# A change to a kernel

A Trainium2 kernel in raw Bass. Each change is traced through the code before it is run; then its result is given, and at the end why.

## The inputs

From the reference program:

~~~python
D_MODEL = 1024
BATCH = 1
SEQ = 256
DEPTH = 1
DEC_BATCH = 8
DEC_SEQ = 8
PAST_LEN = 2048
PAGE_SIZE = 128
MIX_WIDTH = D_MODEL
ATTN_WIDTH = MIX_WIDTH // 2
CONV_CH = MIX_WIDTH - ATTN_WIDTH
N_HEADS = 8
HEAD_DIM = ATTN_WIDTH // N_HEADS
MOBA_BLOCK = 256
MOBA_TOPK = 3
Q_CHUNK = 32
CONV_K = 31
GN_GROUPS = 8
D_FF = ((8 * D_MODEL // 3 + 255) // 256) * 256
DEEPNORM_ALPHA = (2.0 * DEPTH) ** 0.25
DEEPNORM_BETA = (8.0 * DEPTH) ** -0.25
LN_EPS = 1e-5
NEG_INF = -1e30
kernel_name = 'hymba_moba_conformer_macaron_decoder_step'
_drawn_inputs = setup_inputs
def setup_inputs(seed: int = 0) -> dict:
    key = jax.random.key(seed)
    ks = jax.random.split(key, 32)
    n_pages = PAST_LEN // PAGE_SIZE
    n_pool = (DEC_BATCH * n_pages * 5) // 4
    f32 = jnp.float32
    def nrm(k, shape, s):
        return jax.random.normal(k, shape, f32) * s
    w_in = nrm(ks[8], (DEPTH, D_MODEL, 3 * ATTN_WIDTH + 2 * CONV_CH), D_MODEL ** -0.5)
    w_in = w_in.at[:, :, 2 * ATTN_WIDTH:3 * ATTN_WIDTH].multiply(DEEPNORM_BETA)
    page_table = jax.random.permutation(ks[5], n_pool)[:DEC_BATCH * n_pages].reshape(DEC_BATCH, n_pages).astype(jnp.int32)
    return {
        'x_prompt': nrm(ks[0], (BATCH, SEQ, D_MODEL), 1.0),
        'x_sample': nrm(ks[1], (DEC_BATCH, DEC_SEQ, D_MODEL), 1.0),
        'cache_k': nrm(ks[2], (DEPTH, n_pool, N_HEADS, PAGE_SIZE, HEAD_DIM), 1.0),
        'cache_v': nrm(ks[3], (DEPTH, n_pool, N_HEADS, PAGE_SIZE, HEAD_DIM), 1.0),
        'state_conv': nrm(ks[4], (DEPTH, DEC_BATCH, CONV_K - 1, CONV_CH), 1.0),
        'page_table': page_table,
        'c_prompt': nrm(ks[6], (BATCH, D_MODEL), 1.0),
        'c_sample': nrm(ks[7], (DEC_BATCH, D_MODEL), 1.0),
        'w_ada': nrm(ks[9], (DEPTH, D_MODEL, 9 * D_MODEL), D_MODEL ** -0.5),
        'b_ada': nrm(ks[10], (DEPTH, 9 * D_MODEL), 0.02),
        'ffn1_wg': nrm(ks[11], (DEPTH, D_MODEL, D_FF), D_MODEL ** -0.5),
        'ffn1_wu': nrm(ks[12], (DEPTH, D_MODEL, D_FF), D_MODEL ** -0.5),
        'ffn1_wd': nrm(ks[13], (DEPTH, D_FF, D_MODEL), D_FF ** -0.5 * DEEPNORM_BETA),
        'w_in': w_in,
        'w_dw': nrm(ks[14], (DEPTH, CONV_K, CONV_CH), CONV_K ** -0.5),
        'b_dw': nrm(ks[15], (DEPTH, CONV_CH), 0.02),
        'gn_g': 1.0 + nrm(ks[16], (DEPTH, CONV_CH), 0.05),
        'gn_b': nrm(ks[17], (DEPTH, CONV_CH), 0.02),
        'beta_attn': 1.0 + nrm(ks[18], (DEPTH, ATTN_WIDTH), 0.05),
        'beta_conv': 1.0 + nrm(ks[19], (DEPTH, CONV_CH), 0.05),
        'w_out': nrm(ks[20], (DEPTH, MIX_WIDTH, D_MODEL), MIX_WIDTH ** -0.5 * DEEPNORM_BETA),
        'ffn2_wg': nrm(ks[21], (DEPTH, D_MODEL, D_FF), D_MODEL ** -0.5),
        'ffn2_wu': nrm(ks[22], (DEPTH, D_MODEL, D_FF), D_MODEL ** -0.5),
        'ffn2_wd': nrm(ks[23], (DEPTH, D_FF, D_MODEL), D_FF ** -0.5 * DEEPNORM_BETA),
        'ln_g': 1.0 + nrm(ks[24], (DEPTH, 3, D_MODEL), 0.05),
        'ln_b': nrm(ks[25], (DEPTH, 3, D_MODEL), 0.02),
    }
def setup_inputs(seed=0):
    import zlib
    import numpy as np
    out = dict(_drawn_inputs(seed))
    spreads = {}
    factors = {'b_dw': 8.0, 'gn_g': 7.606, 'gn_b': 22.089, 'beta_attn': 64.0, 'beta_conv': 8.0}
    for name, (base, spread) in spreads.items():
        noise = np.random.default_rng([zlib.crc32(name.encode()), seed]).standard_normal(out[name].shape)
        drawn = base * np.exp(spread * noise) if base else spread * noise
        out[name] = __import__('jax').numpy.asarray(drawn.astype(out[name].dtype))
    for name, factor in factors.items():
        out[name] = (out[name] * factor).astype(out[name].dtype)
    return out
~~~

## The kernel

This version passes the check below. Parts that the changes do not touch are left out, as marked.

~~~python
from contextlib import ExitStack
import numpy as np
import concourse.bass as bass
from concourse import mybir
F32 = mybir.dt.float32
F32R = mybir.dt.float32r
I32 = mybir.dt.int32
U32 = mybir.dt.uint32
ALU = mybir.AluOpType
ACT = mybir.ActivationFunctionType
AX = mybir.AxisListType.X
AXY = mybir.AxisListType.XY
P = 128
D = 1024
NCH = D // P
# ... lines 16 to 35 left out
UC = 256
RING = 4
UMAX = NCH * UC
CB = ST + SEQ + DB * (ST + DT)
SB = ST + DT
QG = 32
# ... lines 42 to 52 left out
C_GOUT = C_GSUM + QG
C_EPSQ = C_GOUT + P
C_N = C_EPSQ + 1
def constants():
# ... lines 57 to 59 left out
    c[:, C_LN:C_LN + P] = 1.0 / D
# ... lines 61 to 64 left out
    for r in range(9):
        c[r::QG, C_SEL + r] = 1.0
# ... lines 67 to 81 left out
    for e in range(2):
        for r_ in range(2):
            at = C_TURN + QG * (2 * e + r_)
            c[:, at:at + QG] = ((h[:, None] == 2 * (col[None, :QG] // 8) + e) & (r[:, None] == r_) & (t[:, None] == col[None, :QG] % 8))
    c[:, C_GSUM:C_GSUM + 2] = (p[:, None] // 64 == np.arange(2)[None, :]) / 64.0
    c[:, C_GOUT:C_GOUT + P] = p[:, None] % QG == col[None, :] // 64
    return c
UP1, DN1, WIN, WOUT, UP2, DN2 = (0, 8, 22), (22, 30, 12), (34, 42, 10), (44, 50, 4), (48, 54, 22), (70, 76, 12)
ADA0 = 8
KVN, KV_RING = 64, 10
KV_LAST = (0, 1, 2, 3, 4, 5, 8, 9, 0, 1, 4, 5, 2, 3)
ACT_HIGH = (8 + 2, 8 + 5)
THIRD = 6
ADAN = 9 * D // UC
# ... lines 96 to 107 stand in the diff
STATE_AT = 4
TOKENS_AT = (6, 10, 12, 18)
QUERIES_AT = 17
# ... lines 111 to 141 left out
def slot_w(phase, u):
# ... lines 143 to 146 left out
    if phase[0] == UP2[0] and u < 2:
        return 1 + u
    return u % SLOTS
def slot_before(phase, u):
# ... lines 151 to 156 left out
    if phase[0] == UP2[0] and u < 4:
        return (WOUT[0] + 1, WOUT[0] + 2, WOUT[0] + 3, UP2[0])[u]
# ... lines 159 to 163 left out
def build(nc, i, o):
    es = ExitStack()
    with es:
        def sb(name, shape, dt=F32, stack=es):
            return stack.enter_context(nc.sbuf_tensor(name, shape, dt))
        def sem(name):
            return es.enter_context(nc.semaphore(name))
        bank = es.enter_context(nc.psum_tensor("bank", [P, 8, 512], F32))
# ... lines 172 to 180 left out
        adaT = sb("adaT", [P, 72, 9])
        raw = sb("raw", [P, RING, UMAX])
        with ExitStack() as scope:
            kT = sb("kT", [P, 2, UMAX], F32, scope)
            kvw = sb("kvw", [P, 2, UMAX], F32, scope)
            araw = sb("araw", [P, 2, UMAX], F32, scope)
# ... lines 187 to 190 left out
        par1 = sb("par1", [P, 120])
# ... lines 192 to 195 left out
        cT = sb("cT", [P, NCH, QG])
        pages = sb("pages", [1, DB * NPG], I32)
        tmp = sb("tmp", [P, 4, T])
        rows = sb("rows", [P, 2, UC])
# ... lines 200 to 210 left out
        with ExitStack() as scope:
# ... lines 212 to 216 left out
            qb = sb("qb", [P, DB, NH, QG], F32, scope)
            qo = sb("qo", [P, DB, NHP, QG], F32, scope)
# ... lines 219 to 245 left out
        grow, brow = raw[:, 0, 0:D], raw[:, 0, D:2 * D]
        grow_s, brow_s = raw[:, 1, 0:D // 2], raw[:, 1, D // 2:D]
        t_mean, t_sq, t_std, t_inv = (rows[:, 1, 4 * n:4 * n + 3] for n in range(4))
        gsam = rows[:, 0, :].rearrange("p (c k) -> p c k", c=NCC)
# ... lines 250 to 253 left out
        def landed(phase, u):
            return kvw[:, u, :] if phase is WOUT and u < 2 else raw[:, (phase[1] + u) % RING, :]
        def kv_raw(kvi):
# ... lines 257 to 259 left out
            return raw[:, k, :] if k < RING else (araw, kvw)[k // 2 - 2][:, k % 2, :]
# ... lines 261 to 267 left out
        ld_c, c_t, ld_ident = sem("ld_c"), sem("c_t"), sem("ld_ident")
        own_moved, gate_moved, third_prompt, third_sample = sem("own_moved"), sem("gate_moved"), sem("third_prompt"), sem("third_sample")
        ld_con, ld_par, ld_x, ld_pages, ld_state = sem("ld_con"), sem("ld_par"), sem("ld_x"), sem("ld_pages"), sem("ld_state")
        raw_in = [sem(f"raw_in{k}") for k in range(RING)]
        kv_in = [sem(f"kv_in{k}") for k in range(KV_RING)]
        w_hi, w_lo, w_used, ada_used = sem("w_hi"), sem("w_lo"), sem("w_used"), sem("ada_used")
        ada_in = [sem("ada_in0"), sem("ada_in1")]
        wo_in = [sem("wo_in0"), sem("wo_in1")]
        par_t, x_t, c_zero, c_silu, par_ready, x_in = (sem(n) for n in ("par_t", "x_t", "c_zero", "c_silu", "par_ready", "x_in"))
        ada_row, ada_t, ada_out = (sem(n) for n in ("ada_row", "ada_t", "ada_out"))
        m_ready, mh_ready, ml_ready, ax_ready, y_ready = (sem(n) for n in ("m_ready", "mh_ready", "ml_ready", "ax_ready", "y_ready"))
        shift_ready, xs_ready, mean_ready, yc_ready, sq_ready, sqsum_step, var_ready, std_ready, xn_ready, x_ready = (
            sem(n) for n in ("shift_ready", "xs_ready", "mean_ready", "yc_ready", "sq_ready", "sqsum_step", "var_ready", "std_ready",
                             "xn_ready", "x_ready"))
        rest_ready, dsq_ready, vd_ready, yd_ready, nr_ready, spread_mm, xd_ready = (
            sem(n) for n in ("rest_ready", "dsq_ready", "vd_ready", "yd_ready", "nr_ready", "spread_mm", "xd_ready"))
        g_ready = [sem("g_ready1"), sem("g_ready2")]
        silu_ready = [sem("silu_ready1"), sem("silu_ready2")]
        u_ready = [sem("u_ready1"), sem("u_ready2")]
        h_ready = [sem("h_ready1"), sem("h_ready2")]
        hh_ready = [sem("hh_ready1"), sem("hh_ready2")]
        hl_ready = [sem("hl_ready1"), sem("hl_ready2")]
        n_ready = sem("n_ready")
        dve_step, act_step, pool_step = sem("dve_step"), sem("act_step"), sem("pool_step")
        win_mm, sig_ready, glu_ready, u_out = (sem(n) for n in ("win_mm", "sig_ready", "glu_ready", "u_out"))
        tok_t, tok_out, st_t, st_in, gl_t, gl_out = (sem(n) for n in ("tok_t", "tok_out", "st_t", "st_in", "gl_t", "gl_out"))
        pad_ready, conv_ready = sem("pad_ready"), sem("conv_ready")
        ps_mm, ps_ready, pmax_ready, pexp, pp_ready, pp_t, pp_out, pv_mm, pv_out = (
            sem(n) for n in ("ps_mm", "ps_ready", "pmax_ready", "pexp", "pp_ready", "pp_t", "pp_out", "pv_mm", "pv_out"))
        q_zero, q_ready = sem("q_zero"), sem("q_ready")
        gs_copy, gsum_ready, gate_mm, nmax_ready, swap_mm, rsum_mm, ri_ready = (
            sem(n) for n in ("gs_copy", "gsum_ready", "gate_mm", "nmax_ready", "swap_mm", "rsum_mm", "ri_ready"))
        kt_ready, kt_low, kt_high, k_used, s_evac, own_ready, eb_ready, ex_ready, pt_ready, pt_evac, v_used, av_evac = (
            sem(n) for n in ("kt_ready", "kt_low", "kt_high", "k_used", "s_evac", "own_ready", "eb_ready", "ex_ready",
                             "pt_ready", "pt_evac", "v_used", "av_evac"))
        acc_ready, acc_evac, at_mm = sem("acc_ready"), sem("acc_evac"), sem("at_mm")
        conv_prompt, conv_sample = sem("conv_prompt"), sem("conv_sample")
        gm_mm, gc_ready, gq_ready, gv_mm, gs_ready, gx_ready, gy_ready = (
            sem(n) for n in ("gm_mm", "gc_ready", "gq_ready", "gv_mm", "gs_ready", "gx_ready", "gy_ready"))
        gr_ready, ge_mm = sem("gr_ready"), sem("ge_mm")
        ld_rows, centred = sem("ld_rows"), sem("centred")
        ysum_step = sem("ysum_step")
        mf_ready = sem("mf_ready")
        fold_step, fold_ready = sem("fold_step"), sem("fold_ready")
        out_t, out_row, stored = sem("out_t"), sem("out_row"), sem("stored")
        stored_early, stored_conv = sem("stored_early"), sem("stored_conv")
        N_EARLY = 2 + DB + 1
        X_AT = 1
        def mod_chunks(u):
            return range(u - 2, u) if u and u % 2 == 0 else ()
# ... lines 318 to 329 stand in the diff
            _, page = nc.values_load_multi_w_load_instructions(
                pages[0:1, NPG * b:NPG * b + NPG], engines=[engine], min_val=0, max_val=NPOOL - 1,
                skip_runtime_bounds_check_because="a page table holds indices into the pool, as the reference reads it")
            return page
        def load_pages(eng, cache, kvi, page, xs=range(4)):
            slot = kv_raw(kvi)
            for x in xs:
                src = i["cache_" + cache][0][bass.ds(page[2 * x], 1)]
# ... lines 338 to 343 left out
        def _(sp):
# ... lines 345 to 347 left out
            def load(phase, u, src, size, wait):
                if wait is not None:
                    sp.wait_ge(*wait)
                k = slot_of(phase, u)
                sp.dma_start(raw[:, k, 0:size].rearrange("p (k c) -> p k c", c=UC), src).then_inc(raw_in[k], 16)
            def w_free(phase, u, u_=RING):
                if phase is UP2 and u_ < 2:
                    return (v_used, 24 + 7 + u)
# ... lines 356 to 365 stand in the diff
                sp.dma_start(raw[:, u % RING, :].rearrange("p (k c) -> p k c", c=UC),
                             cols(i["w_ada"], slice(UC * ADA_ORDER[u], UC * ADA_ORDER[u] + UC))).then_inc(raw_in[u % RING], 16)
                if u == 1:
                    sp.dma_start(xrow[:, 0:2, :], i["x_prompt"][0].rearrange("(t p) f -> p t f", p=P)).then_inc(ld_x, 16)
                    sp.dma_start(xrow[0:NS, 2, :], i["x_sample"].rearrange("b t f -> (b t) f")).then_inc(ld_x, 16)
            def down_weights(ffn, u):
                w = i[f"ffn{ffn + 1}_wd"][0].rearrange("(k p) c -> p k c", p=P)
                nb, third = down_unit(u)
# ... lines 374 to 393 stand in the diff
            down_weights(0, 3)
            for u in range(0, DN1[2], 2):
                if u:
                    load_ada(down_ada(u), down_ada(u))
                for n in DN_LEAD[u // 2]:
                    down_weights(0, n)
            sp.dma_start(pages[:, :], i["page_table"].rearrange("b n -> (b n)").unsqueeze(0)).then_inc(ld_pages, 16)
            sp.dma_start(o["conv_sample_new"][0, :, 0:ST - DT, :], i["state_conv"][0, :, DT:ST, :]).then_inc(stored, 16)
            for u, b in enumerate(WIN_ORDER):
                load(WIN, u, cols(i["w_in"], slice(UC * b, UC * b + UC)), NCH * UC, w_free(WIN, u))
                if u == RING - 1:
                    sp.wait_ge(w_used, DN1[0] + DN1[2])
# ... lines 406 to 425 left out
            def load_wout_rows(u):
                sp.wait_ge(kt_ready, 2 * (24 + 7 + u))
                sp.dma_start(kvw[:, u, :].rearrange("p (k c) -> p k c", c=2 * UC),
                             cols(i["w_out"], slice(0, 2 * UC))[:, WOUT_ROWS[u]:WOUT_ROWS[u] + 4, :]).then_inc(wo_in[u], 16)
            for kvi in range(KVN):
# ... lines 431 to 436 left out
                if before is not None:
                    cache_b, jb, kb = kv_chunk(before)
                    sp.wait_ge(*((kt_ready, 2 * (8 * jb + kb + 1)) if cache_b == "k" else (v_used, 8 * jb + kb + 1)))
                elif kvi < RING:
                    sp.wait_ge(w_lo, WIN[0] + WIN[2] - RING + kvi + 1)
                elif kvi < 9:
# ... lines 443 to 452 left out
                    store_conv()
                if kvi == KVN - RING - 1:
                    load_wout_rows(0)
# ... lines 456 to 462 stand in the diff
            sp.wait_ge(w_lo, DN2[0] + 9)
            for dst, name in ((grow, "ln_g"), (brow, "ln_b")):
                sp.dma_start(dst, i[name][0, 2].unsqueeze(0).to_broadcast([P, D])).then_inc(ld_rows, 16)
            sp.wait_ge(w_lo, DN2[0] + 10)
            for dst, name in ((grow_s, "ln_g"), (brow_s, "ln_b")):
                for h in range(2):
                    sp.dma_start(dst[64 * h:64 * h + 64, :], i[name][0, 2, 512 * h:512 * h + 512].unsqueeze(0).to_broadcast([NS, D // 2])).then_inc(ld_rows, 16)
            for n, (tt, half) in enumerate(OUT_GROUPS):
                sp.wait_ge(out_row, n + 1)
                if tt < 2:
                    c = slice(512 * half, 512 * half + 512)
# ... lines 474 to 482 left out
        def _(pool):
            def y_sums(n):
                for q in range(1, 2 if n == 1 else 4):
# ... lines 486 to 488 left out
                    pool.tensor_tensor(tmp[:, 3, :], yT[:, 0, :] if q == 1 else tmp[:, 3, :], yT[:, q, :], ALU.add).then_inc(ysum_step, 1)
            def late_sum(n):
                pool.wait_ge(y_ready, 8 * n + 6)
                pool.wait_ge(shift_ready, n + 1)
                pool.tensor_tensor(tmp[:, 3, :], yT[:, 4, :], yT[:, 5, :], ALU.add).then_inc(ysum_step, 1)
            def square_sum(n, q):
# ... lines 495 to 497 left out
                pool.tensor_tensor(tmp[:, 2, :], tmp[:, 0, :] if q == 1 else tmp[:, 2, :], tmp[:, q % 2, :], ALU.add).then_inc(sqsum_step, 1)
# ... lines 499 to 510 left out
            for n, name in enumerate(("b_dw", "gn_g", "gn_b", "beta_attn", "beta_conv")):
# ... lines 512 to 514 left out
            pool.wait_ge(ada_out, FOLD)
            sc = adaT[:, :, :].rearrange("p (s k n) r -> p s k n r", s=3, k=3)[:, 1:3, 1]
            sh = adaT[:, :, :].rearrange("p (s k n) r -> p s k n r", s=3, k=3)[:, 1:3, 0]
# ... lines 518 to 526 left out
            pool.tensor_scalar(par1[:, 96:112], par1[:, 96:112], ALPHA, None, ALU.mult).then_inc(fold_ready, 1)
            norm(0)
            pool.wait_ge(w_used, DN1[0] + DN1[2])
# ... lines 530 to 536 left out
            for c in range(1, NCC):
# ... lines 538 to 543 left out
                for k in range(THIRD if c == 3 else 0, TAPS):
# ... lines 545 to 550 left out
                    if k:
                        pool.wait_ge(pool_step, steps)
                        last = k == TAPS - 1
                        pool.tensor_tensor(acc_c, acc_c, to, ALU.add).then_inc(conv_ready if last else pool_step, 1)
# ... lines 555 to 559 left out
        def _(act):
            def hi(phase, u, size=NCH * UC, more=0):
                k = (phase[1] + u) % RING
                if phase is WOUT and u < 2:
# ... lines 564 to 569 left out
                if phase is WIN and u == 0:
                    act.wait_ge(ada_used, ADAN)
                if phase is WOUT and u < 2:
                    act.wait_ge(k_used, 32)
                if phase is WOUT and u == 2:
# ... lines 575 to 582 left out
            act.activation(cT[:, :, 0:9].rearrange("p k r -> p r k"), bank[:, 0, 384:456].rearrange("p (r k) -> p r k", r=9), ACT.Silu).then_inc(c_silu, 1)
            def ada_rows(a, a_, b=4):
                act.wait_ge(ada_used, a + 1)
                if a_ >= 2:
                    act.wait_ge(ada_t, a - 1)
                act.copy(rows[:, a_ % 2, :], bank[:, b + a_ % 2, 0:UC]).then_inc(ada_row, 1)
# ... lines 589 to 592 left out
            for u in range(ADA0):
                ada_rows(u, u)
# ... lines 595 to 601 left out
                split_m(u)
            hi(UP1, 0)
            split_m(ADA0)
# ... lines 605 to 611 stand in the diff
                            hi(phase, n, more=2 * (pair - pair_))
                        else:
                            hi_down(down, n - phase[2])
                    for cc in range(2):
                        if cc == 0:
                            act.wait_ge(gr, pair + 1)
                        else:
                            act.wait_ge(w_used, phase[0] + 2 * pair + 1)
                        if pair_:
                            act.wait_ge(hr, 2 * pair + cc - 1)
# ... lines 622 to 629 stand in the diff
                        act.copy(hh[:, bass.ds(2 * pair + cc, 1), :].rearrange("p a t -> p (a t)"), tmp[:, 2 + cc, :]).then_inc(hhr, 1)
# ... lines 631 to 638 stand in the diff
                    act.wait_ge(yc_ready, 2 * n + q // 2 + 1)
                else:
                    act.wait_ge(y_ready, 8 * n + q + 1)
                if q >= 2:
                    act.wait_ge(sqsum_step, 5 * n + max(q - 2, 1))
# ... lines 644 to 651 stand in the diff
                        hi(nxt, u + SLOTS - phase[2])
                    if u == 7:
                        for q in range(4):
# ... lines 655 to 658 left out
            def next_x(n, q):
                at = 8 * n + q
                act.activation(xT[:, q, :], yT[:, q, :], ACT.Identity, scale=par1[:, 72 + at:73 + at], bias=par1[:, 96 + at:97 + at]).then_inc(x_ready, 1)
            def norm(n, first, meanwhile=lambda: None):
                act.wait_ge(ld_con, 16)
                act.activation(warm[:, :], con[:, C_EPS:C_EPS + 1], ACT.Sqrt)
                for q in range(first, NCH):
# ... lines 666 to 695 left out
            up(0, UP1, DN1)
            down(DN1, WIN, 0)
# ... lines 698 to 883 left out
            hi(UP2, 0)
            for q in range(4):
                square(1, q)
            hi(UP2, 1)
            norm(1, 4, lambda: hi(UP2, 2))
            up(1, UP2, DN2)
# ... lines 890 to 897 left out
        def _(dve):
            step = [0]
            def link(ins):
                ins.then_inc(dve_step, 1)
                step[0] = step[0] + 1
                dve.wait_ge(dve_step, step[0])
            def lo(phase, u, size=NCH * UC, more=0):
# ... lines 905 to 909 left out
            dve.memset(cT[:, :, :], 0.0).then_inc(c_zero, 1)
            dve.wait_ge(par_t, 1)
            dve.tensor_copy(par1[:, :], bank[:, 1, 0:120]).then_inc(par_ready, 1)
# ... lines 913 to 915 left out
            one = par1[:, 0:72].rearrange("p (a b n) -> p a b n", a=3, b=3)[:, :, 1, :]
            link(dve.tensor_scalar(one, one, 1.0, None, ALU.add))
            def ada_turn(a, a_, b=6):
                dve.wait_ge(ada_t, a + 1)
# ... lines 920 to 925 stand in the diff
            def samples(ap):
                return ap[:, SEQ:T].rearrange("p (b t) -> p b t", b=DB)
            def vec(sub, kind, n):
                return adaT[:, (3 * sub + kind) * NCH + n, :]
            def per_seq(v):
                return v[:, 1:9].unsqueeze(2).to_broadcast([P, DB, DT])
            def modulate(sub, n):
                x, y = xT[:, n, :], yT[:, n, :]
                sc, sh = vec(sub, 1, n), vec(sub, 0, n)
                dve.tensor_scalar(y[:, 0:SEQ], x[:, 0:SEQ], sc[:, 0:1], sh[:, 0:1], ALU.mult, ALU.add)
                link(dve.tensor_tensor(samples(y), samples(x), per_seq(sc), ALU.mult))
                dve.tensor_tensor(samples(y), samples(y), per_seq(sh), ALU.add).then_inc(m_ready, 1)
# ... lines 938 to 940 left out
            def add_residual(sub, n, src, ready):
                dve.wait_ge(*ready)
                g = vec(sub, 2, n)
                dve.scalar_tensor_tensor(yT[:, n, 0:SEQ], src[:, 0:SEQ], g[:, 0:1], xT[:, n, 0:SEQ], ALU.mult, ALU.add)
                link(dve.tensor_tensor(samples(yT[:, n, :]), samples(src), per_seq(g), ALU.mult))
# ... lines 946 to 952 stand in the diff
                            lo(phase, n, more=2 * (pair - pair_))
                        else:
# ... lines 955 to 970 stand in the diff
                        f = bass.ds(2 * pair + cc, 1)
                        dve.tensor_tensor(hl[:, f, :].rearrange("p a t -> p (a t)"), tmp[:, 2 + cc, :],
                                          hh[:, f, :].rearrange("p a t -> p (a t)").bitcast(F32), ALU.subtract).then_inc(hlr, 1)
                up_pairs(dve, body)
            def shift(n):
                sums = bank[:, NORM_BANKS[n][0]:NORM_BANKS[n][0] + 1, 0:T].to_broadcast([P, 2, T])
                dve.wait_ge(shift_ready, n + 1)
                for q in (0, 1):
                    y = yT[:, 2 * q:2 * q + 2, :]
                    dve.scalar_tensor_tensor(y, sums, -2.0, y, ALU.mult, ALU.add).then_inc(yc_ready, 1)
                for q in (2, 3):
                    x = xT[:, 2 * q:2 * q + 2, :]
                    dve.scalar_tensor_tensor(x, sums, -2.0, x, ALU.mult, ALU.add).then_inc(xs_ready, 1)
                dve.wait_ge(xs_ready, 2 * n + 2)
            def down(sub, phase, nxt, n0):
                dve.wait_ge(*((ax_ready, 1) if sub == 0 else (x_ready, 16)))
                for u in range(phase[2]):
# ... lines 988 to 990 left out
                        shift(sub)
                    if u + SLOTS < phase[2]:
# ... lines 993 to 1000 stand in the diff
                            add_residual(sub, n, bank[:, 4 + 2 * (nb % 2) + cc, :],
                                         (n_ready, n0 + nb + 1) if cc == 0 else (w_used, phase[0] + u + 1))
                            if nxt is not None and last and cc == 0:
                                lo(nxt, u + SLOTS - phase[2])
                            if nxt is None and last and cc == 0:
                                dve.wait_ge(ysum_step, 4 * sub + 4)
                                dve.wait_ge(y_ready, 8 * sub + 7)
                                dve.tensor_tensor(tmp[:, 3, :], tmp[:, 3, :], yT[:, 6, :], ALU.add).then_inc(ysum_step, 1)
                                dve.wait_ge(sqsum_step, 5 * sub + 5)
                                dve.wait_ge(sq_ready, 8 * sub + 7)
                                dve.tensor_tensor(tmp[:, 2, :], tmp[:, 2, :], tmp[:, 0, :], ALU.add).then_inc(sqsum_step, 1)
            def norm(n, after=lambda: None):
                d = bank[:, NORM_BANKS[n][1]:NORM_BANKS[n][1] + 1, 0:T].to_broadcast([P, 2, T])
# ... lines 1014 to 1027 left out
                def scale(q0, q1):
                    y = yT[:, q0:q1, :].rearrange("p c (g t) -> p c g t", g=2)
                    dve.wait_ge(yd_ready, 4 * n + q0 // 2 + 1)
                    dve.tensor_tensor(y, y, scales.unsqueeze(1).to_broadcast([P, q1 - q0, 2, NSPREAD]), ALU.mult).then_inc(xn_ready, q1 - q0)
                def samples_of(q0, q1):
# ... lines 1033 to 1036 left out
                    def rows_of(v):
                        return v[:, n, q0:q1, 1:9].unsqueeze(3).to_broadcast([P, n_q, DB, DT])
                    link(dve.tensor_tensor(sample_part(uT), sample_part(yT), rows_of(fold_g), ALU.mult))
                    dve.tensor_tensor(sample_part(uT), sample_part(uT), rows_of(fold_b), ALU.add).then_inc(m_ready, n_q)
# ... lines 1041 to 1054 left out
            for u in range(ADA0 + 1):
                if u >= 1:
                    ada_turn(u - 1, u - 1)
                if u == 2:
                    dve.wait_ge(x_in, 6)
                if mod_chunks(u):
                    dve.wait_ge(ada_out, u)
                for n in mod_chunks(u):
                    modulate(0, n)
                for n in mod_chunks(u):
                    low(n, n + 1)
# ... lines 1066 to 1072 stand in the diff
            norm(0, lambda: lo(WIN, 2))
            dve.wait_ge(ada_out, ADAN)
            half_gate(2)
            def conv_taps(c, first, last, on_prompt, on_sample):
                sum_c = yT[:, NCC + c, :]
                for k in range(first, last):
                    sam = cbuf[:, c, ST + SEQ:CB].rearrange("p (b k) -> p b k", b=DB)[:, :, k:k + DT]
                    w = dwT[:, NCC * k + c:NCC * k + c + 1]
                    if k == 0:
                        dve.wait_ge(x_ready, 8)
                        dve.tensor_scalar(sum_c[:, 0:SEQ], cbuf[:, c, k:k + SEQ], w, par2[:, c:c + 1], ALU.mult, ALU.add).then_inc(on_prompt, 1)
                        dve.tensor_scalar(samples(sum_c), sam, w, par2[:, c:c + 1], ALU.mult, ALU.add).then_inc(on_sample, 1)
                    else:
                        dve.wait_ge(on_prompt, k)
                        dve.scalar_tensor_tensor(sum_c[:, 0:SEQ], cbuf[:, c, k:k + SEQ], w, sum_c[:, 0:SEQ], ALU.mult, ALU.add).then_inc(on_prompt, 1)
                        dve.wait_ge(on_sample, k)
                        dve.scalar_tensor_tensor(samples(sum_c), sam, w, samples(sum_c), ALU.mult, ALU.add).then_inc(on_sample, 1)
            def first_taps(first, last):
                conv_taps(0, first, last, conv_prompt, conv_sample)
            def prompt_scores(h):
# ... lines 1093 to 1096 left out
                dve.scalar_tensor_tensor(sc, con[:, C_REL:C_REL + 384], 2.0 ** -(h + 1), bank[:, 6, 0:384], ALU.mult, ALU.add).then_inc(ps_ready, 1)
# ... lines 1098 to 1100 left out
            def prompt_probs(h):
                dve.wait_ge(pexp, h + 1)
                link(dve.reciprocal(pr[:, h % 3, :], pz[:, h % 3, :]))
                dve.tensor_scalar(ps_[:, h % 3, 0:P], ps_[:, h % 3, 0:P], pr[:, h % 3, 0:1], None, ALU.mult)
                dve.tensor_scalar(ps_[:, h % 3, P:3 * P], ps_[:, h % 3, P:3 * P], pr[:, h % 3, 1:2], None, ALU.mult).then_inc(pp_ready, 1)
            for u, b in enumerate(WIN_ORDER):
                for cc in range(2):
# ... lines 1108 to 1125 left out
                    if head_scored(slot - 1) is not None:
                        prompt_probs(head_scored(slot - 1))
                    if head_scored(slot) is not None:
                        prompt_scores(head_scored(slot))
            def score_chunk(j, g):
# ... lines 1131 to 1140 left out
                dve.scalar_tensor_tensor(sc, con[:, C_POS:C_POS + 512], con[:, C_M:C_M + 1], sbk, ALU.mult, ALU.add).then_inc(s_evac, 1)
# ... lines 1142 to 1252 left out
            for u in range(WOUT[2]):
# ... lines 1254 to 1256 left out
                for cc in range(2):
                    n = 2 * u + cc
                    add_residual(1, n, bank[:, 2 * (u % 2) + cc, :], (n_ready, 4 + u + 1) if cc == 0 else (w_used, WOUT[0] + u + 1))
                    if n == 3:
                        for q in (2, 3):
                            dve.wait_ge(ysum_step, 4 + q - 1)
                            dve.wait_ge(y_ready, 8 + q + 1)
                            dve.tensor_tensor(tmp[:, 3, :], tmp[:, 3, :], yT[:, q, :], ALU.add).then_inc(ysum_step, 1)
# ... lines 1265 to 1270 left out
            def centre_rows(n):
# ... lines 1272 to 1275 left out
                c = slice(512 * half, 512 * half + 512)
                dve.scalar_tensor_tensor(yrow[:, tt, c], bank[:, OUT_BANKS[n], :], t_mean[:, tt:tt + 1], grow[:, c] if tt < 2 else grow_s,
                                         ALU.subtract, ALU.mult).then_inc(centred, 1)
            def scale_rows(n):
                tt, half = OUT_GROUPS[n]
                dve.wait_ge(centred, n + 1)
                c = slice(512 * half, 512 * half + 512)
                dve.scalar_tensor_tensor(yrow[:, tt, c], yrow[:, tt, c], t_inv[:, tt:tt + 1], brow[:, c] if tt < 2 else brow_s,
                                         ALU.mult, ALU.add).then_inc(out_row, 1)
            dve.wait_ge(rest_ready, 3)
            link(dve.tensor_copy(t_mean, bank[:, 0:3, 0]))
            link(dve.tensor_tensor(t_sq, t_mean, t_mean, ALU.mult))
# ... lines 1288 to 1291 left out
            link(dve.reciprocal(t_inv, t_std))
# ... lines 1293 to 1297 left out
        def _(pe):
# ... lines 1299 to 1317 left out
            def ada_turn(a, a_, b=6):
                pe.wait_ge(ada_row, a + 1)
                if a_ >= 2:
                    pe.wait_ge(ada_out, a - 1)
                for cc in range(2):
                    ins = pe.matmul(bank[:, b + a_ % 2, 9 * cc:9 * cc + 9], rows[:, a_ % 2, P * cc:P * cc + P], con[:, C_SEL:C_SEL + 9],
                                    start=True, stop=True)
                ins.then_inc(ada_t, 1)
            def ada_product(a, a_, src, arrived, b=4):
                pe.wait_ge(*arrived)
                if a_ >= 2:
                    pe.wait_ge(ada_row, a - 1)
                for kk in range(NCH):
# ... lines 1331 to 1338 stand in the diff
            pe.wait_ge(c_silu, 1)
            for u in range(ADA0):
                ada_product(u, u, raw[:, u % RING, :], (raw_in[u % RING], 16 * (u // RING + 1)))
                if u == 1:
                    turn_params()
                if u >= 1:
                    ada_turn(u - 1, u - 1)
                if u == X_AT:
                    turn_x()
                if 3 <= u < ADA0 - 1:
                    keep_clock_early(6)
            ada_turn(ADA0 - 1, ADA0 - 1)
            keep_clock_early(6)
            def product(b, slot, cc, parts, start=True, stop=True, ready=None):
                for n, (kk, h_, l_) in enumerate(parts):
                    if ready is not None:
                        ready(n)
                    c = slice(UC * kk + P * cc, UC * kk + P * cc + P)
# ... lines 1357 to 1360 left out
            def products(targets, parts, ready, start=True, stop=True):
                for n, (kk, h_, l_) in enumerate(parts):
                    ready(n)
                    for b, slot, cc, done in targets:
                        c = slice(UC * kk + P * cc, UC * kk + P * cc + P)
# ... lines 1366 to 1371 left out
            def modulated_products(targets, mh0, ml0):
                def high(q):
                    pe.wait_ge(mh_ready, mh0 + q + 1)
                    for b, slot, cc, done in targets:
                        c = slice(UC * q + P * cc, UC * q + P * cc + P)
                        pe.matmul(bank[:, b, 0:T], wh(slot)[:, c], mh[:, q, :], start=q == 0, stop=False)
                        pe.matmul(bank[:, b, 0:T], wl(slot)[:, c], mh[:, q, :], start=False, stop=False)
                def rest(q, target):
                    b, slot, cc, done = target
                    c = slice(UC * q + P * cc, UC * q + P * cc + P)
                    return pe.matmul(bank[:, b, 0:T], wh(slot)[:, c], ml[:, q, :], start=False, stop=q == NCH - 1)
                for p in range(NCH // 2):
# ... lines 1384 to 1390 left out
                pe.wait_ge(ml_ready, ml0 + NCH)
                for target in targets:
                    rest(NCH - 2, target)
                    rest(NCH - 1, target).then_inc(target[3], 1)
            def first_unit(slot, done, w0, ml0):
                pe.wait_ge(w_hi, w0 + 1)
                for q in range(NCH):
                    pe.wait_ge(ml_ready, ml0 + q + 1)
                    for cc in range(2):
                        c = slice(UC * q + P * cc, UC * q + P * cc + P)
# ... lines 1401 to 1403 left out
                for q in range(NCH):
                    for cc in range(2):
                        c = slice(UC * q + P * cc, UC * q + P * cc + P)
                        ins = pe.matmul(bank[:, cc, 0:T], wl(slot)[:, c], mh[:, q, :], start=False, stop=q == NCH - 1)
                        if q == NCH - 1:
                            ins.then_inc(done[cc], 1)
            def m_parts(order):
# ... lines 1411 to 1417 stand in the diff
                                           24, ml0)
                        return
                    for x in range(2):
                        u, u_ = 2 * pair + x, 2 * pair_ + x
                        if pair_ == 0 and x == 0:
                            first_unit(slot_w(phase, u_), (gr, w_used), phase[0], ml0)
                        pe.wait_ge(w_lo, phase[0] + u + 1)
                        for cc in range(2):
                            if pair_:
                                pe.wait_ge((sr, hr)[x], 2 * pair + cc - 1)
# ... lines 1428 to 1440 stand in the diff
                pe.matmul(bank[:, NORM_BANKS[n][0], 0:T], lnones, tmp[:, 3, :], start=True, stop=True).then_inc(shift_ready, 1)
            def down(ffn, phase, n0):
                hlr = hl_ready[ffn]
                if ffn == 0:
                    pe.wait_ge(silu_ready[0], NF)
# ... lines 1446 to 1454 stand in the diff
                    for cc in range(2):
                        if nb >= 2 and third == 0:
                            pe.wait_ge(y_ready, n0 + 2 * (nb - 2) + cc + 1)
                        ready = (lambda n: pe.wait_ge(hlr, 8 * third + n + 1)) if nb == 0 and cc == 0 else None
                        parts = [(kk, hh[:, 8 * third + kk, :], hl[:, 8 * third + kk, :]) for kk in range(DN_CHUNKS[third])]
                        ins = product(4 + 2 * (nb % 2) + cc, slot_w(phase, u), cc, parts, start=third == 0, stop=third == 2, ready=ready)
                        if cc:
                            ins.then_inc(w_used, 1)
                        elif third == 2:
# ... lines 1464 to 1471 stand in the diff
            def norm(n):
                _, full, rest, sq, out = NORM_BANKS[n]
                def spread(b, src, part):
                    for g in range(2):
                        ins = pe.matmul(bank[HG * g:HG * g + HG, b, 0:NSPREAD], lnones[:, 0:HG], src[:, NSPREAD * g:NSPREAD * g + NSPREAD],
                                        start=part == 0, stop=part == 2)
# ... lines 1478 to 1499 left out
            up(0, UP1, 0)
            down(0, DN1, 0)
# ... lines 1502 to 1507 stand in the diff
            def turn_state():
                pe.wait_ge(ld_state, 32)
# ... lines 1510 to 1540 left out
            def prompt_qk(h):
                r = slice(64 * (h % 2), 64 * (h % 2) + 64)
# ... lines 1543 to 1554 left out
            def prompt_pv(h):
# ... lines 1556 to 1559 left out
                r = slice(64 * (h % 2), 64 * (h % 2) + 64)
# ... lines 1561 to 1823 left out
    arrays, ins, outs = {}, {}, {}
# ... lines 1825 to 1827 left out
        ins[name] = nc.dram_tensor(f"in_{name}", a.shape, mybir.dt.from_np(a.dtype), kind="ExternalInput").ap()
# ... lines 1829 to 1833 left out
~~~

## The check

Each version is built for the chip and then run in the instruction-level simulator with its race detector on. The run must end, and the outputs must be finite and agree with the reference within bounds. A version can fail by a data race, a semaphore race, a deadlock, NaN or inf, wrong values, a read of memory that it has not written, or a refusal by the build. The simulator fills memory that was never written with NaN and refuses most reads of bytes that still belong to an earlier tile.

## Change 1, to the kernel above

~~~diff
--- before.py
+++ after.py
@@ -96,12 +96,14 @@
 ADA_DN = ADAN - 6
 FOLD = 32
 ADA_ORDER = [0, 4, 1, 5, 2, 6, 3, 7]
+SLABS = 4
 DN_CHUNKS = (8, 8, 6)
 DN_LEAD = ((4,), (5,), (6, 7), (8, 9), (10, 11), ())
 def down_unit(n):
     return n // 3, n % 3
 def down_ada(u):
     return ADA_DN + u // 2
+ADA_DONE = {2: 6, 10: 0}
 def down_size(u):
     return DN_CHUNKS[u % 3] * UC
 WIN_ORDER = [8, 6, 4, 0, 2, 5, 1, 3, 9, 7]
@@ -318,12 +320,14 @@
         block = es.enter_context(nc.Block())
         def up_pairs(eng, body):
             for pair in range(3):
-                body(pair, pair)
+                body(pair, pair, 0)
             with eng.Fori(0, 3) as g:
-                body(3 + 2 * g, 3)
-                body(4 + 2 * g, 4)
-            body(9, 9)
-            body(10, 10)
+                body(3 + 2 * g, 3, g)
+                body(4 + 2 * g, 4, g)
+            body(9, 9, 0)
+            body(10, 10, 0)
+        def part_of(a_, g=0):
+            return a_ // SLABS + g
         def ada_count(a):
             return 8 * (a - ADA0 - a % 2) + 16
         def page_numbers(b, engine=mybir.EngineType.SP):
@@ -356,10 +360,12 @@
                 return (w_lo, phase[0] + u - RING + 1) if phase[0] + u_ >= RING else (ada_used, ADA0 + u - RING + 1)
             def cols(w, c):
                 return w[0].rearrange("(k p) c -> p k c", p=P)[:, :, c]
-            def load_ada(a, a_):
+            def load_ada(a, a_, g=0):
                 if a_ >= ADA0 + 2:
                     sp.wait_ge(ada_used, a - 1)
-                sp.dma_start(araw[:, a_ % 2, :].rearrange("p (k c) -> p k c", c=UC), cols(i["w_ada"], bass.ds(UC * a, UC))).then_inc(ada_in[a_ % 2], 16)
+                n = 2 * (a_ % SLABS)
+                sp.dma_start(araw[:, a_ % 2, :].rearrange("p (k c) -> p k c", c=D),
+                             cols(i["w_ada"], bass.ds(D * part_of(a_, g), D))[:, n:n + 2, :]).then_inc(ada_in[a_ % 2], 16)
             for u in range(ADA0):
                 if u >= RING:
                     sp.wait_ge(ada_used, u - RING + 1)
@@ -374,20 +380,20 @@
                 n = DN_CHUNKS[third]
                 phase = (DN1, DN2)[ffn]
                 load(phase, u, w[:, 8 * third:8 * third + n, UC * nb:UC * nb + UC], n * UC, w_free(phase, u))
-            def load_up(phase, ffn):
-                def body(pair, pair_):
-                    for x, w in enumerate((i[f"ffn{ffn + 1}_wg"], i[f"ffn{ffn + 1}_wu"])):
-                        load(phase, 2 * pair_ + x, cols(w, bass.ds(UC * pair, UC)), NCH * UC, w_free(phase, 2 * pair + x, 2 * pair_ + x))
-                        if ffn == 0 and pair_ == 10 and x == 1:
-                            down_weights(0, 0)
-                            down_weights(0, 1)
-                        if ffn == 0 and pair_:
-                            load_ada(ADA0 + 2 * pair + x, ADA0 + 2 * pair_ + x)
-                    if ffn == 0 and pair_ == 0:
-                        for x in range(2):
-                            load_ada(ADA0 + x, ADA0 + x)
-                up_pairs(sp, body)
-            load_up(UP1, 0)
+            def load_pair(phase, ffn, pair, pair_):
+                for x, w in enumerate((i[f"ffn{ffn + 1}_wg"], i[f"ffn{ffn + 1}_wu"])):
+                    load(phase, 2 * pair_ + x, cols(w, bass.ds(UC * pair, UC)), NCH * UC, w_free(phase, 2 * pair + x, 2 * pair_ + x))
+            def load_first_up(pair, pair_, g):
+                for x in range(2):
+                    load_ada(ADA0 + 2 * pair + x, ADA0 + 2 * pair_ + x, g)
+                if pair_ < 9:
+                    load_pair(UP1, 0, pair + 2, pair_ + 2)
+                elif pair_ == 9:
+                    down_weights(0, 0)
+                    down_weights(0, 1)
+            load_pair(UP1, 0, 0, 0)
+            load_pair(UP1, 0, 1, 1)
+            up_pairs(sp, load_first_up)
             down_weights(0, 2)
             load_ada(down_ada(0), down_ada(0))
             sp.dma_start(con[:, C_LN:C_N], i["consts"][:, C_LN:C_N]).then_inc(ld_con, 16)
@@ -456,7 +462,7 @@
             load_wout_rows(1)
             for u in range(2, WOUT[2]):
                 load(WOUT, u, cols(i["w_out"], slice(UC * u, UC * u + UC)), NCH * UC, (v_used, 24 + u + 1))
-            load_up(UP2, 1)
+            up_pairs(sp, lambda pair, pair_, g: load_pair(UP2, 1, pair, pair_))
             store_values()
             for u in range(DN2[2]):
                 down_weights(1, u)
@@ -605,7 +611,7 @@
             hi(UP1, 1)
             def up(ffn, phase, down):
                 gr, sr, hr, hhr = g_ready[ffn], silu_ready[ffn], h_ready[ffn], hh_ready[ffn]
-                def body(pair, pair_):
+                def body(pair, pair_, g):
                     def hi_next(n):
                         n += 2 * pair_
                         if n < phase[2]:
@@ -622,8 +628,6 @@
                         act.activation(tmp[:, cc, :], bank[:, cc, 0:T], ACT.Silu).then_inc(sr, 1)
                     if ffn == 0 or pair_:
                         hi_next(2)
-                    if ffn == 0:
-                        ada_rows(ADA0 + 2 * pair, ADA0 + 2 * pair_)
                     hi_next(3)
                     for cc in range(2):
                         act.wait_ge(hr, 2 * pair + cc + 1)
@@ -631,8 +635,6 @@
                     if ffn == 1 and pair_ == 0:
                         for q in range(4, NCH):
                             next_x(1, q)
-                    if ffn == 0:
-                        ada_rows(ADA0 + 2 * pair + 1, ADA0 + 2 * pair_ + 1)
                 up_pairs(act, body)
             def square(n, q):
                 if q < 4:
@@ -644,8 +646,6 @@
                 act.activation(tmp[:, q % 2, :], yT[:, q, :], ACT.Square).then_inc(sq_ready, 1)
             def down(phase, nxt, n):
                 for u in range(phase[2]):
-                    if phase is DN1 and u % 2 == 0:
-                        ada_rows(down_ada(u), down_ada(u), b=0)
                     if u + SLOTS < phase[2]:
                         hi_down(phase, u + SLOTS)
                     elif nxt is not None:
@@ -920,6 +920,11 @@
                 at = 2 * (ADA_ORDER[a] if isinstance(a, int) and a < len(ADA_ORDER) else a)
                 dve.tensor_tensor(adaT[:, bass.ds(at, 2), :], bank[:, b + a_ % 2, 0:18].rearrange("p (c r) -> p c r", c=2),
                                   par1[:, bass.ds(at, 2)].unsqueeze(2).to_broadcast([P, 2, 9]), ALU.add).then_inc(ada_out, 1)
+            def ada_part(part, b):
+                dve.wait_ge(ada_used, SLABS * part + SLABS)
+                link(dve.transpose(rows[:, 0, :], bank[:, b, 0:UC]))
+                dve.tensor_tensor(adaT[:, bass.ds(NCH * part, NCH), :], rows[:, 0, :].rearrange("p (n r) -> p n r", r=QG)[:, :, 0:9],
+                                  par1[:, bass.ds(NCH * part, NCH)].unsqueeze(2).to_broadcast([P, NCH, 9]), ALU.add).then_inc(ada_out, SLABS)
             def half_gate(sub):
                 g = adaT[:, (3 * sub + 2) * NCH:(3 * sub + 3) * NCH, :]
                 link(dve.tensor_scalar(g, g, 0.5, None, ALU.mult))
@@ -946,7 +951,7 @@
                 dve.tensor_tensor(samples(yT[:, n, :]), samples(yT[:, n, :]), samples(xT[:, n, :]), ALU.add).then_inc(y_ready, 1)
             def up(ffn, phase, down):
                 sr, ur, hr, hhr, hlr = silu_ready[ffn], u_ready[ffn], h_ready[ffn], hh_ready[ffn], hl_ready[ffn]
-                def body(pair, pair_):
+                def body(pair, pair_, g):
                     def lo_next(n):
                         n += 2 * pair_
                         if n < phase[2]:
@@ -955,16 +960,14 @@
                             lo_down(down, n - phase[2])
                     if ffn == 0 or pair_:
                         lo_next(2)
-                    if ffn == 0 and pair_:
-                        ada_turn(ADA0 + 2 * pair - 1, ADA0 + 2 * pair_ - 1)
+                    if ffn == 0 and pair_ and pair_ % 2 == 0:
+                        ada_part(part_of(ADA0 + 2 * pair_ - 1, g), 6)
                     for cc in range(2):
                         dve.wait_ge(sr, 2 * pair + cc + 1)
                         dve.wait_ge(*((ur, pair + 1) if cc == 0 else (w_used, phase[0] + 2 * pair + 2)))
                         if pair_:
                             dve.wait_ge(hlr, 2 * pair + cc - 1)
                         dve.tensor_tensor(tmp[:, 2 + cc, :], bank[:, 2 + cc, 0:T], tmp[:, cc, :], ALU.mult).then_inc(hr, 1)
-                    if ffn == 0:
-                        ada_turn(ADA0 + 2 * pair, ADA0 + 2 * pair_)
                     lo_next(3)
                     for cc in range(2):
                         dve.wait_ge(hhr, 2 * pair + cc + 1)
@@ -993,8 +996,8 @@
                         lo_down(phase, u + SLOTS)
                     elif nxt is not None and not last:
                         lo(nxt, u + SLOTS - phase[2])
-                    if phase is DN1 and u % 2 == 0:
-                        ada_turn(down_ada(u), down_ada(u), b=2)
+                    if phase is DN1 and u in ADA_DONE:
+                        ada_part(part_of(down_ada(u)), ADA_DONE[u])
                     if third == 2:
                         for cc in range(2):
                             n = 2 * nb + cc
@@ -1066,7 +1069,6 @@
             lo(UP1, 0)
             lo(UP1, 1)
             up(0, UP1, DN1)
-            ada_turn(ADA_DN - 1, ADA_DN - 1)
             dve.wait_ge(ada_out, 12)
             half_gate(0)
             down(0, DN1, WIN, 0)
@@ -1331,8 +1333,18 @@
                     g = QG * (kk % 4)
                     ins = pe.matmul(bank[g:g + QG, b + a_ % 2, 0:UC], cT[:, kk, :], src[:, UC * kk:UC * kk + UC], start=kk < 4, stop=kk >= 4)
                 ins.then_inc(ada_used, 1)
-            def ada_later(a, a_, b=4):
-                ada_product(a, a_, araw[:, a_ % 2, :], (ada_in[a_ % 2], 8 * (a - a_) + ada_count(a_)), b)
+            def ada_later(a, a_, b=6):
+                pe.wait_ge(ada_in[a_ % 2], 8 * (a - a_) + ada_count(a_))
+                s = a_ % SLABS
+                if s == 0:
+                    pe.wait_ge(ada_out, a)
+                slab = araw[:, a_ % 2, :].rearrange("p (k n q) -> p k n q", k=2, n=NCH)
+                for kk in range(2):
+                    for g in range(4):
+                        q = slice(QG * g, QG * g + QG)
+                        ins = pe.matmul(bank[q, b, 0:UC].rearrange("p (n q) -> p n q", q=QG), cT[:, 2 * s + kk, :], slab[:, kk, :, q],
+                                        start=s == 0 and kk == 0, stop=s == SLABS - 1 and kk == 1)
+                ins.then_inc(ada_used, 1)
             def keep_clock_early(count):
                 for _ in range(count):
                     pe.matmul(bank[:, 3, 0:P], ident, ident, start=True, stop=True)
@@ -1411,7 +1423,7 @@
                 return [(kk, mh[:, kk, :], ml[:, kk, :]) for kk in order]
             def up(ffn, phase, ml0):
                 gr, sr, ur, hr = g_ready[ffn], silu_ready[ffn], u_ready[ffn], h_ready[ffn]
-                def body(pair, pair_):
+                def body(pair, pair_, g):
                     if pair_ == 0 and ffn == 1:
                         pe.wait_ge(w_lo, phase[0] + 2)
                         modulated_products([(2 * x + cc, slot_w(phase, x), cc, ((gr, ur)[x], w_used)[cc]) for x in range(2) for cc in range(2)],
@@ -1428,13 +1440,10 @@
                             if pair_ or x:
                                 ins = product(2 * x + cc, slot_w(phase, u_), cc, m_parts(range(NCH)))
                                 ins.then_inc((gr, ur)[x] if cc == 0 else w_used, 1)
-                            if ffn == 0 and cc == 0 and (pair_ or x):
-                                ada_turn(ADA0 + u - 1, ADA0 + u_ - 1)
-                        if ffn == 0:
-                            ada_later(ADA0 + u, ADA0 + u_)
+                    if ffn == 0:
+                        for x in range(2):
+                            ada_later(ADA0 + 2 * pair + x, ADA0 + 2 * pair_ + x)
                 up_pairs(pe, body)
-                if ffn == 0:
-                    ada_turn(ADA_DN - 1, ADA_DN - 1)
             def shift(n):
                 pe.wait_ge(ld_con, 16)
                 pe.wait_ge(ysum_step, 4 * n + 3)
@@ -1446,9 +1455,9 @@
                 for u in range(phase[2]):
                     nb, third = down_unit(u)
                     if ffn == 0 and u % 2 == 0:
-                        ada_later(down_ada(u), down_ada(u), b=0)
+                        ada_later(down_ada(u), down_ada(u), b=6 if part_of(down_ada(u)) == 7 else 0)
                     if ffn == 0 and nb == 1 and third == 0:
-                        pe.wait_ge(ada_out, ADA_DN)
+                        pe.wait_ge(ada_out, 32)
                     pe.wait_ge(w_lo, phase[0] + u + 1)
                     if u == 9:
                         pe.wait_ge(yc_ready, 4 * ffn + 2)
@@ -1464,8 +1473,6 @@
                             ins.then_inc(n_ready, 1)
                         if u == 7 and cc == 0:
                             shift(2 * ffn)
-                    if ffn == 0 and u % 2 == 0:
-                        ada_turn(down_ada(u), down_ada(u), b=2)
             def keep_clock(b, count):
                 for _ in range(count):
                     pe.matmul(bank[:, b, 0:T], lnones, con[:, C_REL:C_REL + T], start=True, stop=True)
@@ -1502,6 +1509,7 @@
             pe.wait_ge(ld_con, 16)
             norm(0)
             pe.wait_ge(w_lo, WIN[0] + 2)
+            pe.wait_ge(ada_out, ADAN)
             modulated_products([(2 * u + cc, slot_w(WIN, u), cc, (win_mm, w_used)[cc]) for u in range(2) for cc in range(2)], 8, 8)
             def evacuated(u, cc):
                 return ((u_out, glu_ready, sig_ready)[win_kind(u)], win_count(u, cc))
~~~

### Trace

1. Hunks in order.
 - Constants: `SLABS = 4`, `ADA_DONE = {2: 6, 10: 0}`.
 - `up_pairs` passes `g` to `body`; new `part_of`.
 - `load_ada`: loads 2 k-chunks by 1024 columns into `araw`, on `ada_in`.
 - SP: `load_pair` and `load_first_up` reorder the `raw` and `araw` loads. UP2 uses `load_pair`.
 - ACT: every `ada_rows` in `up` and `down` goes.
 - DVE: `ada_part` (transpose of a bank into `rows[:, 0, :]`, add into `adaT`, `ada_out` += 4) replaces `ada_turn` in `up` and `down`.
 - PE: `ada_later` accumulates in bank 6 or 0. The later turns go, one wait becomes `ada_out` 32, and a wait on `ADAN` is added before WIN.

2. Indices. In the loop, pair 3+2g has a = 14+4g, 15+4g; `part_of(14, g)` = 3+g, slabs 2 and 3. Pair 4+2g has a = 16+4g, 17+4g, part 4+g, slabs 0 and 1. Pair 10 has a = 28, 29: part 7, slabs 0 and 1. Down has 30, 31 (part 7) and 32 to 35 (part 8). All agree with a//4 and a%4.

3. Layout. `UMAX` = 2048 = 2·8·128, so `slab` is [128, 2, 8, 128]. PE puts ada[r, 128n+32g+q] at bank partition 32g+r, column 32n+q. The Trainium skill's Vector engine page says the DVE transpose works on independent 32×32 blocks, giving `rows[32g+q, 32n+r]`. That matches the `(n r)` view, `adaT` index 8·part+n and the `par1` column. `cT` rows 9 to 31 were set to zero. Values are right.

4. Accumulation bits. Is a group cleared by another quadrant's start? Each g writes its own 32-partition quadrant, with start only at s = 0, kk = 0. The PSUM page of the Trainium skill gives the zero region as bank × quadrants written, so quadrants do not disturb each other.

5. `ada_in`. Unit 8 waits 16, unit 10 waits 32, unit 14+4g waits 32g+64. Each parity receives one load of 16 per two units. `load_ada` waits `ada_used` ≥ a-1, so unit a-2 has left the slot. Closed.

6. SP order. Pairs 0 and 1 load first, then ada 8, 9, pair 2, ada 10 (waits 9), 11, pair 3, up to pair 10 at body 8. Body 9 loads down 0 and 1, body 10 loads ada 28, 29. Pair p's weights need at most PE's pair p-2, which is already issued. No cycle; slot order in `raw` is kept.

7. `ada_out`. First eight turns give 8. Part 2 at pair 2 gives 12; parts 3, 4, 5 at pairs 4, 6, 8 give 24; part 6 at pair 10 gives 28; part 7 at down u = 2 gives 32; part 8 at u = 10 gives 36. PE waits 8, 12, ..., 28, 32 at s = 0. Unit 12 comes after pair 2's products, and DVE's part 2 needs `ada_used` 12, from PE's pair 1. No deadlock. `FOLD` = 32 covers parts 3, 4, 6, 7, and `half_gate(0)` at 12 covers part 2.

8. Banks. Bank 6 is held through part 7, and down's nb = 1 waits 32 before banks 6 and 7. Bank 0 is held for units 32 to 35 until DVE's read at u = 10; WIN's products wait 36. Does `shift(0)` or `norm(0)` touch bank 0 before that? `NORM_BANKS` and most of `norm` are left out. The old unit 34 wrote bank 0 at u = 8 with no wait on the shift's readers, so bank 0 is unlikely as the shift bank; the norm stays undecided.

9. `rows[:, 0, :]`. DVE's first transpose follows its own wait on `ada_t` 8, so PE has read the earlier contents. ACT no longer writes it in `up` and `down`. Closed.

10. The same-engine dependency inside `ada_part`: `link(dve.transpose(rows[:, 0, :], ...))`, then an add that reads `rows[:, 0, :]`. Does the wait in `link` hold on every trip? `link` is `ins.then_inc(dve_step, 1)`, `step[0] = step[0] + 1`, `dve.wait_ge(dve_step, step[0])`. `step[0]` is a Python number advanced when the code is built. `up_pairs` emits `body(4 + 2 * g, 4, g)` once inside `eng.Fori(0, 3)`, and pair_ = 4 is even, so this `link` sits in a runtime loop. The old loop body had `ada_turn`, which does not call `link`, and no printed loop line did.

11. Trips, with N the value of `step[0]` after this link. g = 0 (pair 4): `dve_step` goes N-1 to N, the wait for N holds the add until the transpose ends. g = 1 (pair 6): `dve_step` is already N, so the wait for N passes at once and the add may read `rows[:, 0, :]` while the transpose writes it. g = 2 (pair 8): it starts at N+1, the same. After the loop the semaphore stands two ahead of `step[0]`: part 6's link waits N+1 at a value of N+2, and later links in `half_gate` and `add_residual` are void too.

12. Does anything else order the two? They are adjacent; the only wait between them is the void one. The Vector engine page of the Trainium skill warns that the DRAIN does not make a same-engine read-after-write safe without a semaphore. Program order therefore does not close it.

13. Which kind comes first? All `dve_step` increments come from one engine in order and the wait is simply already satisfied, so the visible fault is the unordered access to `rows[:, 0, :]`. Stale rows would also give wrong `adaT` values, but the race is met first, at pair 6 of UP1, on every schedule. The bank 0 question of step 8 is only possible. Forecast: a data race on `rows[:, 0, :]` between the DVE transpose and the add behind it, in the second loop trip.

Verdict before the run: it fails with a data race (chance of passing: 6 in 100).

### Result

The version failed with a data race.

~~~text
RaceCondition: Single-core race (core 0)
READ(rows) without proper synchronization with prior op WRITE(rows) which is DVE instruction #89, but this READ is only synchronized with DVE instructions through #84.
Prior Instruction I-4271 : DVE StreamTranspose wait:S[ada_used]>=R[DVE_tmp_4268] out=[dt.float32@rows_set:[[512, 128], [1, 256]]] in=[dt.float32@bank_set+3072:[[4096, 128], [1, 256]]]  update:S[dve_step]++1
Current Instruction I-4273 : DVE TensorTensor out=[dt.float32@adaT_set:R[DVE_tmp_4284][[648, 128], [1, 72]]] in=[dt.float32@rows_set:[[512, 128], [32, 8], [1, 9]], dt.float32@par1_set:R[DVE_tmp_4278][[120, 128], [1, 8], [0, 9]]] op=AluOpType.add  update:S[ada_out]+=4
~~~

## Trying a fix

Steps 10 and 11 found this fault. The prior write I-4271 (DVE #89) is the transpose in `ada_part`; the current read I-4273, synchronized only through #84, is the add behind it. The build-time `dve_step` target goes stale in `Fori`. A target computed from `part` on `ada_t` fits every trip.

~~~diff
--- before.py
+++ after.py
@@ -923,5 +923,6 @@
             def ada_part(part, b):
                 dve.wait_ge(ada_used, SLABS * part + SLABS)
-                link(dve.transpose(rows[:, 0, :], bank[:, b, 0:UC]))
+                dve.transpose(rows[:, 0, :], bank[:, b, 0:UC]).then_inc(ada_t, 1)
+                dve.wait_ge(ada_t, ADA0 + part - 1)
                 dve.tensor_tensor(adaT[:, bass.ds(NCH * part, NCH), :], rows[:, 0, :].rearrange("p (n r) -> p n r", r=QG)[:, :, 0:9],
                                   par1[:, bass.ds(NCH * part, NCH)].unsqueeze(2).to_broadcast([P, NCH, 9]), ALU.add).then_inc(ada_out, SLABS)
~~~

PE leaves `ada_t` at 8, which DVE awaits before its first transpose; parts 2 to 8 then need exactly 9 to 15, so each add waits for its own transpose. `dve_step` again matches `step[0]`. DVE's increments follow every increment counted by the early waits. The printed code shows no later `ada_t` wait. The main risk is a second fault in bank 0, held from unit 32 until part 8 is read, since parts of the norm are left out. Chance of passing: 77 in 100.

The patched version passed the check.

The pass confirms the cause: each add now waits for its own transpose, on every trip. The fault is cured, not silenced. The patch adds no order beyond the wait that `link` was meant to give, and it keeps the whole change. That `ada_t` has no other late reader was checked only in the printed lines. The run reports no fault on bank 0 in the simulator; the patched version was not run on a chip.

## Why change 1 failed

A wait orders what follows it after an earlier instruction only when its target cannot be reached without that instruction's own increment, or one ordered after it. On a semaphore that only rises, a target fixed when the code is built, in a wait that the same engine meets behind the instruction on every trip of a runtime loop, does so on one trip of that loop at most. This comes from the code of `link` and `up_pairs`. Before the change the loop body called `ada_turn`, whose `ada_t` target was computed from the unit number, and so advanced with the loop. As step 12 says, the DRAIN does not make such a read safe, so a chip is exposed to stale `rows`; this exact pair was not run there.

The trace in hindsight. Steps 10 and 11 decided it, and their recount holds: three increments against one counted leave `dve_step` two ahead after the loop. Step 7's count holds too: parts 2 to 8 bring `ada_out` from 8 to 36.

The voiding of later links, named in step 11, is gone in the patched version. Part 6 waits on `ada_t`, and the links in `half_gate` and `add_residual` count correctly, since the loop no longer raises `dve_step`.

Step 8 rested on left-out lines (`NORM_BANKS`, most of `norm`). The patched version keeps those bank 0 lines and shows no simulator fault there. The failing run does not settle that doubt, and neither run settles it for a chip.

To carry over. When a helper that waits on a Python-side count is called from a body emitted inside a runtime loop, compare the wait value with the semaphore on the second trip and after the loop. If a same-engine read-after-write there rests on such a wait and the semaphore only rises, the target has to advance with the trips.
